# A change to a kernel

A Trainium2 kernel in raw Bass. Each change is traced through the code before it is run; then its result is given, and at the end why.

## The inputs

From the reference program:

~~~python
D_MODEL = 1024
BATCH = 1
SEQ = 4096
DEPTH = 1
CHUNK = 64
HEAD_DIM = 64
A_HEADS = 8
A_LEFT_CHUNKS = 8
A_BAND = (A_LEFT_CHUNKS + 1) * CHUNK
REL_CLIP = 128
B_HEADS = 8
B_KV_HEADS = 2
WINDOW = 128
B_LEFT_CHUNKS = WINDOW // CHUNK - 1
ROPE_THETA = 500000.0
ROT_DIM = HEAD_DIM // 4
D_A = A_HEADS * HEAD_DIM
D_B = B_HEADS * HEAD_DIM
D_BKV = B_KV_HEADS * HEAD_DIM
D_MIX = D_A + D_B
IN_SPLITS = (D_A, D_A, D_A, D_A, D_B, D_BKV, D_BKV, D_B)
D_IN = sum(IN_SPLITS)
PLE_DIM = 256
DN_ALPHA = (2 * DEPTH) ** 0.25
DN_BETA = (8 * DEPTH) ** -0.25
LN_EPS = 1e-5
kernel_name = "hybrid_chunked_relbias_swa_sink_deepnorm"
_drawn_inputs = setup_inputs
def setup_inputs(seed: int = 0) -> dict:
    key = jax.random.key(seed)
    ks = jax.random.split(key, 12)
    f32 = jnp.float32
    x = jax.random.normal(ks[0], (BATCH, SEQ, D_MODEL), f32)
    p = jax.random.normal(ks[1], (DEPTH, BATCH, SEQ, PLE_DIM), f32)
    positions = jnp.broadcast_to(jnp.arange(SEQ, dtype=jnp.int32)[None, :], (BATCH, SEQ))
    col_scales = (1.0, 1.0, DN_BETA, 1.0, 1.0, 1.0, DN_BETA, 1.0)
    col_scale = jnp.concatenate([jnp.full((n,), sc, f32) for n, sc in zip(IN_SPLITS, col_scales)])
    w_in = jax.random.normal(ks[2], (DEPTH, D_MODEL, D_IN), f32) * (D_MODEL ** -0.5) * col_scale
    rel_bias = jax.random.normal(ks[3], (DEPTH, A_HEADS, 2 * REL_CLIP + 1), f32) * 0.1
    sinks = jax.random.normal(ks[4], (DEPTH, B_HEADS), f32) * 0.5
    w_out = jax.random.normal(ks[5], (DEPTH, D_MIX, D_MODEL), f32) * (D_MIX ** -0.5) * DN_BETA
    ln_g = 1.0 + 0.02 * jax.random.normal(ks[6], (DEPTH, D_MODEL), f32)
    ln_b = 0.02 * jax.random.normal(ks[7], (DEPTH, D_MODEL), f32)
    w_ple_proj = jax.random.normal(ks[8], (DEPTH, PLE_DIM, D_MODEL), f32) * (PLE_DIM ** -0.5)
    w_ple_gate = jax.random.normal(ks[9], (DEPTH, D_MODEL, D_MODEL), f32) * (D_MODEL ** -0.5)
    return {"x": x, "p": p, "positions": positions, "w_in": w_in, "rel_bias": rel_bias,
            "sinks": sinks, "w_out": w_out, "ln_g": ln_g, "ln_b": ln_b,
            "w_ple_proj": w_ple_proj, "w_ple_gate": w_ple_gate}
def setup_inputs(seed=0):
    import zlib
    import numpy as np
    out = dict(_drawn_inputs(seed))
    spreads = {}
    factors = {'rel_bias': 22.336, 'sinks': 31.967, 'w_out': 2.887, 'ln_g': 7.508, 'ln_b': 7.858}
    for name, (base, spread) in spreads.items():
        noise = np.random.default_rng([zlib.crc32(name.encode()), seed]).standard_normal(out[name].shape)
        drawn = base * np.exp(spread * noise) if base else spread * noise
        out[name] = __import__('jax').numpy.asarray(drawn.astype(out[name].dtype))
    for name, factor in factors.items():
        out[name] = (out[name] * factor).astype(out[name].dtype)
    return out
~~~

## The kernel

This version passes the check below. Parts that the changes do not touch are left out, as marked.

~~~python
import numpy as np
import concourse.bass as bass
from concourse import mybir
from contextlib import ExitStack
D_MODEL, SEQ, CHUNK, HEAD = 1024, 4096, 64, 64
A_HEADS, A_LEFT, REL_CLIP = 8, 8, 128
B_HEADS, B_KV = 8, 2
THETA, ROT = 500000.0, 16
PLE = 256
LN_EPS = 1e-5
ALPHA = 2.0 ** 0.25
SCALE = HEAD ** -0.5
MASKED = -1e30
P = 128
KT = D_MODEL // P
TB = 512
HALF = SEQ // 2
JB = HALF // TB
D_A, D_B, D_KV = A_HEADS * HEAD, B_HEADS * HEAD, B_KV * HEAD
COL_QK, COL_G, COL_BQ, COL_BK, COL_BV, COL_AV = 0, 1024, 2048, 2560, 2688, 2816
D_IN = COL_AV + D_A
PW = 256
PANELS = 14
UNITS = 104
ROW_BK, ROW_BV = 1024, 1152
ROWS = 1280
NT = SEQ // P
BAND = A_LEFT // 2 + 1
NBW = BAND * P
QUADS = SEQ // TB
PARTS = 8
PART = NT // PARTS
QSLOTS = 4
RING = 4
PT_SLOTS = 4
A_TURN = 2 * NT
A_QUADS = A_TURN // 4
A_DRAIN = 8
B_HALF = SEQ // 2
B_UNITS = B_HALF // (4 * CHUNK)
B_ALL = B_HEADS * B_UNITS
DRAIN_STRIPS = 7
DRAIN_LOADS = 4
STRIPS = 7
B_DRAIN = 9
X_CHUNKS = 4 * JB
X_RING = 3
ALPHA32 = float(np.float32(ALPHA))
def b_unit(u):
    kv, half, i = u // (4 * B_UNITS), u // (2 * B_UNITS) % 2, u // 2 % B_UNITS
    return 2 * kv + u % 2, half, i
def a_unit(turn, i, lag):
    v = i - lag
    if v >= A_TURN or (v < 0 and isinstance(turn, int) and turn == 0):
        return None
    return A_TURN * turn + v, v % A_TURN // NT, v % NT
def build(nc, xT, x, pT, pos, w_in, rel_rev, sinks, w_out, w_gate, w_ple, ln_g, ln_b, rope_const, out):
    f32, f32r, i32 = mybir.dt.float32, mybir.dt.float32r, mybir.dt.int32
    ALU, ACT, AX = mybir.AluOpType, mybir.ActivationFunctionType, mybir.AxisListType
    ctx = ExitStack()
    with ctx:
        def sem(name):
            return ctx.enter_context(nc.semaphore(name))
        def scratch(name, shape):
            return nc.dram_tensor(name, shape, f32, kind="Internal").ap()
# ... lines 66 to 75 left out
        psum = ctx.enter_context(nc.psum_tensor("psum", [P, 8, 512], f32))
        ident = ctx.enter_context(nc.sbuf_tensor("ident", [P, P], f32))
        sink_sb = ctx.enter_context(nc.sbuf_tensor("sink_sb", [P, 2, 4], f32))
        small = ctx.enter_context(nc.sbuf_tensor("small", [P, 64], f32))
        credit = ctx.enter_context(nc.sbuf_tensor("credit", [P, 8], f32))
        a_sum = ctx.enter_context(nc.sbuf_tensor("a_sum", [P, 2, NT], f32))
        a_recip = ctx.enter_context(nc.sbuf_tensor("a_recip", [P, A_HEADS * NT], f32))
        def a_low(r):
            return small[:, r:r + 1]
        stage = ExitStack()
        def sb(name, shape, dt=f32):
            return stage.enter_context(nc.sbuf_tensor(name, shape, dt))
# ... lines 88 to 128 left out
        strip = above.enter_context(nc.sbuf_tensor("strip", [P, STRIPS, D_MODEL], f32))
# ... lines 130 to 169 left out
        bexp_done, bden_step, bnormed = sem("bexp_done"), sem("bden_step"), sem("bnormed")
        bprobsT_done, bprobsT_hi, bprobsT_split = sem("bprobsT_done"), sem("bprobsT_hi"), sem("bprobsT_split")
        bv_done = sem("bv_done")
        bv_ready = sem("bv_ready")
        bvalues_done, by_low_ready, by_summed = sem("bvalues_done"), sem("by_low_ready"), sem("by_summed")
        by_gated = sem("by_gated")
        bgate_loaded = [sem(f"bgate_loaded{i}") for i in range(2)]
        by_stored = [sem(f"by_stored{i}") for i in range(2)]
        cw_loaded = [sem(f"cw_loaded{i}") for i in range(STRIPS)]
        cw_hi_done, cw_split = sem("cw_hi_done"), sem("cw_split")
        ln_loaded = sem("ln_loaded")
        y_two_loaded, y_loaded, g_loaded, p_loaded = ([sem(f"{n}_loaded{i}") for i in range(2)]
                                                      for n in ("y_two", "y", "g", "p"))
        r_loaded = sem("r_loaded")
        y_joined, g_scaled, y_ready = sem("y_joined"), sem("g_scaled"), sem("y_ready")
        xn_loaded = sem("xn_loaded")
        y_hi_done, y_split = sem("y_hi_done"), sem("y_split")
        p_hi_done, p_split = sem("p_hi_done"), sem("p_split")
        mix_done, h_done = sem("mix_done"), sem("h_done")
        hT_done, hT_hi_done, hT_split = sem("hT_done"), sem("hT_hi_done"), sem("hT_split")
        ple_done, gate_done, sig_done = sem("ple_done"), sem("gate_done"), sem("sig_done")
        ple_gated, h2_done = sem("ple_gated"), sem("h2_done")
        ln_step, normalized, scaled = sem("ln_step"), sem("normalized"), sem("scaled")
        shifted = sem("shifted")
        last_scaled, last_shifted = sem("last_scaled"), sem("last_shifted")
        inverse_done, root_done = sem("inverse_done"), sem("root_done")
        out_stored = [sem(f"out_stored{i}") for i in range(3)]
        def split_after(r, units):
            return range(2 * r, 2 * r + 2) if units == 4 and r < 2 else range(r, r + 1) if units == 8 and r < 4 else ()
        def x_after(r):
            return range(2 * (r - 1), 2 * r + (2 if r == 7 else 0)) if r > 0 else ()
        def wait_head(eng, turn, s, t):
            if isinstance(turn, int) and turn == 0 and s == 0:
                if t % PART == 0:
                    eng.wait_ge(first_loaded[t // PART], 16 * (9 if t == 0 else 7))
            elif t == 0:
                eng.wait_ge(job_loaded[s], 144 * (turn + s))
        block = ctx.enter_context(nc.Block())
        @block.sync
        def _(sp):
            for sm in (*unit_stored, *bq_stored, *by_stored, *out_stored):
                sp.sem_inc(sm, 16)
            for sm in y_stored:
                sp.sem_inc(sm, 32)
            def load_panel(col, width):
                sp.dma_start(w_raw[:, :, 0:width],
                             w_in[:, bass.ds(col, width)].rearrange("(k p) n -> p k n", p=P)).then_inc(w_loaded, 16)
            load_panel(COL_QK, PW)
            def store_unit(unit, slot, dst, n=2):
                sp.wait_ge(acc_free, unit + 9)
                src = stage_out[:, slot, 0:n, :]
                if n == 1:
                    src = stage_out[:, slot, 0, :]
                sp.dma_start(dst, src).then_inc(unit_stored[slot], 16)
            def load_x_piece(half, c):
                j, kp = c // 4, c % 4
                sp.wait_ge(x_split, half * X_CHUNKS + max(c - X_RING + 1, 0) + 2)
                sp.dma_start(x_raw[:, c % X_RING, :, :],
                             xT[2 * kp * P:2 * kp * P + 2 * P, half * HALF + j * TB:half * HALF + j * TB + TB]
                             .rearrange("(k p) t -> p k t", p=P)).then_inc(x_loaded[c % X_RING], 16)
            def load_bias(head, s, done):
                for r0, n in ((0, 192), (64, 256)):
                    sp.dma_start(bias[r0:r0 + 64, s, NBW - 256:NBW - 256 + n],
                                 bias_q_d[bass.ds(head * P + r0, 64), 0:n]).then_inc(done, 16)
            def load_job(head, s, piece, done, t0=0, t1=NT):
                cols = slice(t0 * P, t1 * P)
                if piece < 4:
                    dst, c, r0 = ((aq_hi, 0, 0), (aq_hi, 0, HEAD), (aq_lo, 1, 0), (aq_lo, 1, HEAD))[piece]
                    sp.dma_start(dst[r0:r0 + HEAD, s, cols].bitcast(f32), qk_d[c, bass.ds(head * HEAD, HEAD), cols]
                                 ).then_inc(done, 16)
                elif piece < 6:
                    c = piece - 4
                    sp.dma_start(ak[c * HEAD:c * HEAD + HEAD, s, cols].bitcast(f32),
                                 qk_d[c, bass.ds(D_A + head * HEAD, HEAD), cols]).then_inc(done, 16)
                else:
                    sp.dma_start(av[:, s, t0:t1, :].bitcast(f32),
                                 v_d[cols, bass.ds(head, 1), :, :].rearrange("(t p) h c d -> p t (h c d)", p=P)
                                 ).then_inc(done, 16)
            def first_head(part):
                for piece in range(7):
                    load_job(0, 0, piece, first_loaded[part], part * PART, (part + 1) * PART)
            for half in range(2):
# ... lines 252 to 258 left out
                def next_panel(panel, col, width):
                    sp.wait_ge(w_split, 4 * (half * PANELS + panel))
                    load_panel(col, width)
                def rows(row, j):
                    return qk_d[:, bass.ds(row, P), bass.ds(tok + j * TB, TB)].rearrange("c p t -> p c t")
                with sp.Fori(0, 2) as it:
# ... lines 265 to 276 left out
                def load_trig(n):
                    j = n % JB
                    earlier = 0 if n < 2 else 2 * (n - 1) if n <= 9 else n + 7
                    sp.wait_ge(rope_done, half * 20 + earlier + 1)
                    for r0 in (0, HEAD):
                        sp.dma_start(trig[r0:r0 + ROT, j % 2, :, :],
                                     trig_d[:, :, bass.ds(tok + j * TB, TB)].rearrange("c r t -> r c t")
                                     ).then_inc(trig_loaded[j % 2], 16)
# ... lines 285 to 292 left out
                for w in range(2):
# ... lines 294 to 297 left out
                    for j in range(JB):
                        for c in range(2):
                            sp.wait_ge(acc_free, base + 64 + 8 * w + 2 * j + c + 9)
                            for hd, stored in ((0, unit_stored), (1, bq_stored)):
                                sp.dma_start(
                                    bq_d[2 * w + c, :, bass.ds(half * JB + j, 1), :, :, hd, :]
                                    .rearrange("d b c n q -> d (b c n) q"),
                                    stage_out[hd * HEAD:hd * HEAD + HEAD, c, :, :]
                                    .rearrange("d c (n q) -> d (c n) q", q=CHUNK)).then_inc(stored[c], 16)
                        load_trig(4 * w + j + 2)
                next_panel(11, COL_BV, P)
# ... lines 309 to 344 left out
            def load_bq(group, block, which):
                pair, s, _ = b_unit(2 * B_UNITS * group)
                for c in range(2):
                    sp.dma_start(bq[c * HEAD:c * HEAD + HEAD, which, block * 2 * TB:(block + 1) * 2 * TB].bitcast(f32),
                                 bq_d[pair + which, :, s * JB + block, c, :, :, :].rearrange("d n h q -> d (n h q)")
                                 ).then_inc(bq_loaded[block], 16)
            def kv_rows(row, kv, s, c):
                lo_tok, c0, n = (0, CHUNK, B_HALF) if s == 0 else (B_HALF - CHUNK, 0, B_HALF + CHUNK)
                return slice(c0, c0 + n), qk_d[c, row + kv * HEAD:row + kv * HEAD + HEAD, lo_tok:lo_tok + n]
            def load_bk(kv, s, parts=(0, 1)):
                for dst, c in ((bk_hi, 0), (bk_lo, 1)):
                    if c not in parts:
                        continue
                    cols, src = kv_rows(ROW_BK, kv, s, c)
                    for r0 in (0, HEAD):
                        sp.dma_start(dst[r0:r0 + HEAD, s, cols].bitcast(f32), src).then_inc(bk_loaded[s], 16)
            def load_bv(kv, s):
                for c in range(2):
                    cols, src = kv_rows(ROW_BV, kv, s, c)
                    sp.dma_start(bvt[c * HEAD:c * HEAD + HEAD, s, cols], src).then_inc(bv_loaded[s], 16)
            def stage_a(it, load_next):
                for s in range(2):
# ... lines 367 to 369 left out
                    for q in range(QUADS):
# ... lines 371 to 375 left out
                        if q == 0 and more:
                            load_job(head + 1, 1 - s, 4, job_loaded[1 - s])
                            load_job(head + 1, 1 - s, 5, job_loaded[1 - s])
                        if q == 1 and more:
                            load_job(head + 1, 1 - s, 6, job_loaded[1 - s])
                        if q == QUADS - 2 and load_next:
# ... lines 382 to 384 left out
                        if q == QUADS - 1 and load_next:
                            load_job(head + 2, s, 2, job_loaded[s])
                            load_job(head + 2, s, 3, job_loaded[s])
                            load_bias(head + 2, s, job_loaded[s])
                        if not more:
                            if q < JB:
                                load_bq(0, q, 0)
# ... lines 392 to 407 left out
            load_bias(1, 1, job_loaded[1])
            with sp.Fori(0, 3) as it:
                stage_a(it, True)
            stage_a(3, False)
            for stored in y_stored:
                sp.wait_ge(stored, 32 * (A_HEADS * QUADS // QSLOTS + 1))
            sp.wait_ge(recipT_copied, 1)
            sp.dma_start(ra_d.rearrange("a h (t q) -> (a h t) q", q=P).rearrange("(b j) q -> j b q", j=P), recip_t[:, :, :]
                         ).then_inc(recip_stored, 16)
            def gated_rows(t, row, u):
                pair, s, i = b_unit(u)
                t0 = s * B_HALF + i * 4 * CHUNK
                return (t[row + pair * P:row + pair * P + P, t0:t0 + 4 * CHUNK].rearrange("(h d) t -> d h t", h=2))
            def load_bgate(u):
                sp.wait_ge(by_gated, u + 1)
                sp.dma_start(g_b[:, u % 2, :, :], gated_rows(g_d, D_A, u)).then_inc(bgate_loaded[u % 2], 16)
# ... lines 424 to 427 left out
                      + [w_ple[k * P:k * P + P, :] for k in range(2)])
            def load_strip(n):
                sp.dma_start(strip[:, n % STRIPS, :], strips[n]).then_inc(cw_loaded[n % STRIPS], 16)
            def load_tile(t, s):
                cols = bass.ds(t * P, P)
                sp.dma_start(y_two[:, s, :, :], ya_d[:, :, :, :, cols].rearrange("k c h d t -> (h d) (k c) t")
                             ).then_inc(y_two_loaded[s], 16)
                sp.dma_start(g_c[:, s, :, :], g_d[0:D_A, cols].rearrange("(k p) t -> p k t", p=P)
                             ).then_inc(g_loaded[s], 16)
                sp.wait_ge(g_scaled, t)
                for hd in range(2):
                    sp.dma_start(r_c[hd * HEAD:hd * HEAD + HEAD, :, :],
                                 ra_d[:, hd, cols].unsqueeze(0).to_broadcast([HEAD, KT // 2, P])).then_inc(r_loaded, 16)
                sp.dma_start(y_raw[:, s, KT // 2:KT, :], yb_d[:, cols].rearrange("(k p) t -> p k t", p=P)
                             ).then_inc(y_loaded[s], 16)
                if not isinstance(t, int):
                    load_p(t, s)
            def load_p(t, s):
                sp.dma_start(p_raw[:, s, :, :], pT[:, bass.ds(t * P, P)].rearrange("(k p) t -> p k t", p=P)
                             ).then_inc(p_loaded[s], 16)
            def load_x(t, slot):
                sp.dma_start(h[slot][:, :], x[bass.ds(t * P, P), :]).then_inc(xn_loaded, 16)
            def more_strips(n0, count):
                for n in range(n0, n0 + count):
                    sp.wait_ge(cw_split, n - STRIPS + 1)
                    load_strip(n)
            GROUP = 2 * B_UNITS
            strip_steps = [step for step in range(5 * B_ALL // 8, B_ALL) if step % 4 in (1, 2)][:STRIPS]
            for step in range(B_ALL + B_DRAIN - 1):
                group, since = step // GROUP, step % GROUP
                if step % 4 == 3 and group + 1 < 4:
                    sp.wait_ge(bscores_done, step + 1)
                    load_bq(group + 1, since // 4, 0)
                if step % 4 == 0 and 0 < step < 3 * GROUP + 1:
                    load_bq((step - 1) // GROUP + 1, (step - 1) % GROUP // 4, 1)
                if group in (1, 2) and since in (1, 2):
                    load_bk(1, group - 1, (since - 1,))
# ... lines 465 to 472 left out
                if u == B_ALL - 3:
                    sp.wait_ge(bvalues_done, B_ALL)
                    for stored in by_stored:
                        sp.wait_ge(stored, 16 * (3 * GROUP // 2 + 1))
                    load_tile(0, 0)
                if u == B_ALL - 2:
                    more_strips(STRIPS + DRAIN_LOADS, 2)
# ... lines 480 to 486 left out
                if STRIPS <= n < STRIPS + DRAIN_LOADS:
                    more_strips(n, 1)
            def store_out(t, slot, done=None):
                sp.wait_ge(done or shifted, 1 if done else t + 1)
                sp.dma_start(out[bass.ds(t * P, P), :], h[slot][:, :]).then_inc(out_stored[slot], 16)
            load_x(0, 0)
            more_strips(STRIPS + DRAIN_LOADS + 2, 1)
            load_tile(1, 1)
            more_strips(STRIPS + DRAIN_LOADS + 3, len(strips) - STRIPS - DRAIN_LOADS - 3)
            sp.wait_ge(by_stored[0], 16 * 33)
            sp.wait_ge(by_stored[1], 16 * 33)
            sp.sem_inc(b_over, 1)
            for t in range(2):
                load_p(t, t)
            sp.wait_ge(cw_split, len(strips))
            for dst, src in ((lng, ln_g), (lnb, ln_b)):
                sp.dma_start(dst[:, :], bass.AP(tensor=src.tensor, offset=0, ap=[[0, P], [1, D_MODEL]])
                             ).then_inc(ln_loaded, 16)
            def stage_c(t, i, stored, more=True):
                slot = (i + 1) % 3
                if stored is not None:
                    sp.wait_ge(out_stored[slot], stored + 16)
                load_x(t + 1, slot)
                if more:
                    sp.wait_ge(p_split, t + 1)
                    load_tile(t + 2, i % 2)
                store_out(t, i % 3)
            with sp.Fori(0, 5) as it:
                for i in range(6):
                    stage_c(6 * it + i, i, 16 * (2 * it + (i + 1) // 3))
            stage_c(30, 0, 16 * 10, False)
            store_out(31, 1, last_shifted)
            for slot, count in ((0, 11), (1, 11), (2, 10)):
                sp.wait_ge(out_stored[slot], 16 * count + 16)
        @block.gpsimd
        def _(pool):
            pool.memset(ident[:, :], 0.0).then_inc(setup_step, 1)
            pool.wait_ge(setup_step, 1)
            pool.affine_select(out=ident[:, :], in_=ident[:, :], compare_op=ALU.not_equal, fill=1.0, base=0,
                               pattern=[[-1, P]], channel_multiplier=1).then_inc(ident_ready, 1)
            pool.dma_start(rope_c[:, :], rope_const).then_inc(consts_loaded, 16)
            for g in range(SEQ // TB):
                pool.dma_start(work[ROT * g:ROT * g + ROT, 0, :].bitcast(i32),
                               bass.AP(tensor=pos.tensor, offset=TB * g, ap=[[0, ROT], [1, TB]])
                               ).then_inc(consts_loaded, 16)
            for hd in range(2):
                pool.dma_start(sink_sb[64 * hd:64 * hd + 64, 0, :],
                               bass.AP(tensor=sinks.tensor, offset=4 * hd, ap=[[0, 64], [1, 4]]),
                               ).then_inc(consts_loaded, 16)
            pool.wait_ge(setup, 3)
# ... lines 537 to 541 left out
            pool.memset(credit[:, 1:2], 0.0).then_inc(by_gated, 2)
            with pool.Fori(0, 32) as it:
                for s in range(2):
                    pool.wait_ge(by_summed, 2 * it + s + 4)
                    pool.wait_ge(bgate_loaded[s], 16 * it + 16)
                    yb = y_b[:, s, :, :, :].rearrange("p h c q -> p (h c q)")
                    pool.tensor_tensor(yb, yb, g_b[:, s, :, :].rearrange("p h t -> p (h t)"),
                                       ALU.mult).then_inc(by_gated, 1)
            def y_tile(t, s, first=False):
                two = y_two[:, s, :, :].rearrange("p (k c) t -> p k c t", c=2)
                pool.wait_ge(y_two_loaded[s], 8 * (t - s) + 16)
                if not first:
                    pool.wait_ge(y_split, t - 1)
                pool.tensor_tensor(y_raw[:, s, 0:KT // 2, :], two[:, :, 0, :], two[:, :, 1, :], ALU.add).then_inc(y_joined, 1)
                pool.wait_ge(g_loaded[s], 8 * (t - s) + 16)
                pool.wait_ge(r_loaded, 32 * t + 32)
                pool.tensor_tensor(g_c[:, s, :, :], g_c[:, s, :, :], r_c[:, :, :], ALU.mult).then_inc(g_scaled, 1)
                pool.wait_ge(y_joined, t + 1)
                pool.wait_ge(g_scaled, t + 1)
                pool.tensor_tensor(y_raw[:, s, 0:KT // 2, :], y_raw[:, s, 0:KT // 2, :], g_c[:, s, :, :], ALU.mult
                                   ).then_inc(y_ready, 1)
            def scale_shift(t, slot):
                pool.wait_ge(normalized, t + 1)
                pool.tensor_tensor(h[slot][:, :], h[slot][:, :], lng[:, :], ALU.mult).then_inc(scaled, 1)
                pool.wait_ge(scaled, t + 1)
                pool.tensor_tensor(h[slot][:, :], h[slot][:, :], lnb[:, :], ALU.add).then_inc(shifted, 1)
            y_tile(0, 0, True)
            y_tile(1, 1, True)
            pool.wait_ge(ln_loaded, 32)
            with pool.Fori(0, 5) as it:
                for i in range(6):
                    y_tile(6 * it + i + 2, i % 2)
# ... lines 574 to 576 left out
        def _(act):
            act.sem_inc(sig_done, 1)
            def split_w(panel, i, slot, width=PW):
                if i == 0:
                    act.wait_ge(w_loaded, 16 * (panel + 1))
                act.activation(w_hi[:, slot, 2 * i:2 * i + 2, 0:width], w_raw[:, 2 * i:2 * i + 2, 0:width],
                               ACT.Copy).then_inc(w_hi_done, 1)
            def split_x(half, c):
                slot = c % X_RING
                in_half = len(range(slot, X_CHUNKS, X_RING))
                act.wait_ge(x_loaded[slot], 16 * (half * in_half + c // X_RING + 1))
                act.activation(x_hi[:, 2 * (c % 4):2 * (c % 4) + 2, (c // 4) * TB:(c // 4) * TB + TB],
                               x_raw[:, slot, :, :], ACT.Copy).then_inc(x_hi_done, 1)
            for i in range(4):
                split_w(0, i, 0)
            for half in range(2):
# ... lines 593 to 600 left out
                def before(unit, slot):
                    act.wait_ge(acc_done, unit + 1)
                    act.wait_ge(unit_stored[slot], 8 * unit - 8 * slot + 16)
                def split_unit(unit, r):
                    before(unit, r % 2)
                    act.activation(stage_out[:, r % 2, 0, :].bitcast(f32r), psum[:, r % 8, :],
                                   ACT.Copy).then_inc(unit_act, 1)
                def panel(w, slot, units, next_width, unit_fn, last=False):
                    for r in range(units):
                        unit_fn(r)
                        for i in split_after(r, units):
                            if not last or half == 0:
                                split_w(pbase + w + 1, i, 1 - slot, next_width)
                        if last and half == 0:
                            for c in x_after(r):
                                split_x(1, c)
                with act.Fori(0, 2) as it:
                    for s in range(2):
                        def fn(r):
                            split_unit(base + 16 * it + 8 * s + r, r)
# ... lines 621 to 623 left out
                        def fn(r):
                            unit = base + 32 + 16 * it + 8 * s + r
                            act.wait_ge(acc_done, unit + 1)
                            act.wait_ge(acc_free, unit + 7)
                            act.activation(work[:, r % 2, :], psum[:, r % 8, :], ACT.Sigmoid).then_inc(unit_act, 1)
                        panel(4 + 2 * it + s, s, 8, PW, fn)
                def rope_unit(unit, n, bank, slot):
                    rope = half * 20 + n
                    act.wait_ge(acc_done, unit + 1)
                    act.wait_ge(acc_free, unit + 7)
                    act.activation(work[:, slot, :], psum[:, bank, :], ACT.Copy).then_inc(rope_row, 1)
                    act.wait_ge(rope_done, rope + 2)
                    act.wait_ge(unit_stored[slot], 8 * unit - 8 * slot + 16)
                    act.wait_ge(bq_stored[slot], half * 128 + 8 * (min(n, 16 + slot) - slot) + 16)
                    act.activation(stage_out[:, slot, 0, :].bitcast(f32r), work[:, slot, :],
                                   ACT.Copy).then_inc(unit_act, 1)
# ... lines 640 to 643 left out
                def bv(r):
                    before(base + 84 + r, r % 2)
                    act.activation(stage_out[:, r % 2, 0, :].bitcast(f32r), psum[:, 4 + r, :],
                                   ACT.Copy).then_inc(unit_act, 1)
                panel(11, 1, 4, PW, bv)
                for w in range(2):
                    def av_unit(r):
                        before(base + 88 + 8 * w + r, r % 2)
                        dst = stage_out[:, r % 2, :, :].bitcast(f32r).rearrange("p t (h c d) -> p (t h) c d", c=2, d=HEAD)
                        act.activation(dst[:, :, 0, :], psum[:, r % 8, :].rearrange("p (h d) -> p h d", d=HEAD),
                                       ACT.Copy).then_inc(unit_act, 1)
# ... lines 655 to 719 left out
            def strip_hi(n):
                dst, k = strips[n]
                act.wait_ge(cw_loaded[n % STRIPS], 16 * (n // STRIPS + 1))
                if n == KT:
                    act.wait_ge(bv_done, B_ALL // 2)
                act.activation(dst[:, k, :], strip[:, n % STRIPS, :], ACT.Copy).then_inc(cw_hi_done, 1)
            for step in range(B_ALL + B_DRAIN):
                b_step(step)
                if B_ALL <= step < B_ALL + DRAIN_STRIPS:
                    strip_hi(step - B_ALL)
            def y_tile_hi(t, s, first=False):
                act.wait_ge(y_loaded[s], 8 * (t - s) + 16)
                act.wait_ge(y_ready, t + 1)
                if not first:
                    act.wait_ge(mix_done, t)
                act.activation(y_hi[:, :, :], y_raw[:, s, :, :], ACT.Copy).then_inc(y_hi_done, 1)
            def p_tile_hi(t, s, first=False):
                act.wait_ge(p_loaded[s], 8 * (t - s) + 16)
                if not first:
                    act.wait_ge(ple_done, t - 1)
                act.activation(p_hi[:, s, :, :], p_raw[:, s, :, :], ACT.Copy).then_inc(p_hi_done, 1)
            def hT_tile_hi(t):
                act.wait_ge(hT_done, t + 1)
                act.activation(hT_hi[:, :, :].rearrange("p k t -> p (k t)"),
                               psum[:, 2:4, :].rearrange("p a b -> p (a b)"), ACT.Copy).then_inc(hT_hi_done, 1)
            def sigmoid(t):
                act.wait_ge(gate_done, t + 1)
                act.wait_ge(h2_done, t + 1)
                act.activation(sg[:, :], psum[:, 4:6, :].rearrange("p a b -> p (a b)"), ACT.Sigmoid).then_inc(sig_done, 1)
            def root(t):
                act.wait_ge(inverse_done, t + 1)
                act.activation(small[:, 15:16], small[:, 14:15], ACT.Sqrt).then_inc(root_done, 1)
# ... lines 752 to 776 left out
        def _(dve):
# ... lines 778 to 786 left out
            def split_w(panel, i, slot, width=PW):
                dve.wait_ge(w_hi_done, 4 * panel + i + 1)
                dve.tensor_tensor(w_lo[:, slot, 2 * i:2 * i + 2, 0:width], w_raw[:, 2 * i:2 * i + 2, 0:width],
                                  w_hi[:, slot, 2 * i:2 * i + 2, 0:width].bitcast(f32), ALU.subtract).then_inc(w_split, 1)
            step = [0]
            def chain(ins):
                step[0] += 1
                ins.then_inc(ln_step, 1)
                dve.wait_ge(ln_step, step[0])
            def tables():
# ... lines 797 to 808 left out
                ROUND = 12582912.0
# ... lines 810 to 815 left out
                PI = 3.1415925
# ... lines 817 to 819 left out
                chain(dve.tensor_scalar(swap[:, 0, :], swap[:, 0, :], -2.0, 1.0, ALU.mult, ALU.add))
                dve.tensor_scalar(swap[:, 1, :], swap[:, 1, :], rope_c[:, 1:2], None, ALU.mult).then_inc(setup, 1)
            for i in range(4):
                split_w(0, i, 0)
            def split_x(half, c):
                dve.wait_ge(x_hi_done, half * 16 + c + 1)
                at = (slice(None), slice(2 * (c % 4), 2 * (c % 4) + 2), slice((c // 4) * TB, (c // 4) * TB + TB))
                dve.tensor_tensor(x_lo[at], x_raw[:, c % X_RING, :, :], x_hi[at].bitcast(f32), ALU.subtract
                                  ).then_inc(x_split, 1)
            for half in range(2):
# ... lines 830 to 835 left out
                def split_unit(unit, bank, slot):
                    dve.wait_ge(unit_act, unit + 1)
                    dve.tensor_tensor(stage_out[:, slot, 1, :].bitcast(f32r), psum[:, bank, :],
                                      stage_out[:, slot, 0, :], ALU.subtract).then_inc(acc_free, 1)
                def panel(w, slot, units, next_width, unit_fn, last=False):
                    for r in range(units):
                        unit_fn(r)
                        for i in split_after(r, units):
                            if not last or half == 0:
                                split_w(pbase + w + 1, i, 1 - slot, next_width)
                        if last and half == 0:
                            for c in x_after(r):
                                split_x(1, c)
                with dve.Fori(0, 2) as it:
                    for s in range(2):
                        def fn(r):
                            split_unit(base + 16 * it + 8 * s + r, r, r % 2)
# ... lines 853 to 856 left out
                        def fn(r):
                            unit = base + 32 + 16 * it + 8 * s + r
                            dve.wait_ge(unit_act, unit + 1)
                            dve.wait_ge(unit_stored[r % 2], 8 * unit - 8 * (r % 2) + 16)
                            dve.tensor_tensor(stage_out[:, r % 2, 0, :], psum[:, r % 8, :], work[:, r % 2, :],
                                              ALU.mult).then_inc(acc_free, 1)
# ... lines 863 to 891 left out
                    def av_unit(r):
                        dve.wait_ge(unit_act, base + 88 + 8 * w + r + 1)
                        dst = stage_out[:, r % 2, :, :].rearrange("p t (h c d) -> p (t h) c d", c=2, d=HEAD)
                        dve.tensor_tensor(dst[:, :, 1, :].bitcast(f32r),
                                          psum[:, r % 8, :].rearrange("p (h d) -> p h d", d=HEAD),
                                          dst[:, :, 0, :], ALU.subtract).then_inc(acc_free, 1)
                    panel(12 + w, w, 8, PW, av_unit, w == 1)
            CHAINED = step[0]
# ... lines 900 to 990 left out
            def strip_lo(n):
                hi, lo, k = strips[n]
                dve.wait_ge(cw_hi_done, n + 1)
                dve.tensor_tensor(lo[:, k, :], strip[:, n % STRIPS, :], hi[:, k, :].bitcast(f32),
                                  ALU.subtract).then_inc(cw_split, 1)
            for step in range(B_ALL + B_DRAIN):
                b_step(step)
                if B_ALL <= step < B_ALL + DRAIN_STRIPS:
                    strip_lo(step - B_ALL)
            LN0 = CHAINED + 6
            LN_STEPS = 8
            def y_tile_lo(t, s):
                dve.wait_ge(y_hi_done, t + 1)
                dve.tensor_tensor(y_lo[:, :, :], y_raw[:, s, :, :], y_hi[:, :, :].bitcast(f32), ALU.subtract
                                  ).then_inc(y_split, 1)
            def p_tile_lo(t, s):
                dve.wait_ge(p_hi_done, t + 1)
                dve.tensor_tensor(p_lo[:, s, :, :], p_raw[:, s, :, :], p_hi[:, s, :, :].bitcast(f32),
                                  ALU.subtract).then_inc(p_split, 1)
            def residual(t, slot):
                dve.wait_ge(xn_loaded, 16 * t + 16)
                dve.wait_ge(mix_done, t + 1)
                dve.scalar_tensor_tensor(h[slot][:, :], h[slot][:, :], ALPHA32,
                                         psum[:, 0:2, :].rearrange("p a b -> p (a b)"), ALU.mult, ALU.add
                                         ).then_inc(h_done, 1)
            def hT_tile_lo(t):
                dve.wait_ge(hT_hi_done, t + 1)
                dve.tensor_tensor(hT_lo[:, :, :].rearrange("p k t -> p (k t)"),
                                  psum[:, 2:4, :].rearrange("p a b -> p (a b)"),
                                  hT_hi[:, :, :].rearrange("p k t -> p (k t)").bitcast(f32),
                                  ALU.subtract).then_inc(hT_split, 1)
            def layer_norm(t, slot):
                hs = h[slot][:, :]
                dve.wait_ge(ple_done, t + 1)
                dve.wait_ge(sig_done, t + 2)
                dve.tensor_tensor(sg[:, :], sg[:, :], psum[:, 6:8, :].rearrange("p a b -> p (a b)"),
                                  ALU.mult).then_inc(ple_gated, 1)
                dve.wait_ge(ple_gated, t + 2)
                dve.tensor_tensor(hs, hs, sg[:, :], ALU.add).then_inc(h2_done, 1)
                dve.wait_ge(h2_done, t + 2)
                dve.bn_stats(small[:, 0:6], hs[:, 0:512]).then_inc(ln_step, 1)
                dve.bn_stats(small[:, 6:12], hs[:, 512:1024]).then_inc(ln_step, 1)
                dve.wait_ge(ln_step, LN0 + LN_STEPS * t + 2)
                dve.memset(credit[:, 7:8], 0.0)
                dve.bn_aggr(small[:, 12:14], small[:, 0:12]).then_inc(ln_step, 1)
                dve.wait_ge(ln_step, LN0 + LN_STEPS * t + 3)
                var, inv, root, tmp = (small[:, c:c + 1] for c in (13, 14, 15, 16))
                dve.tensor_scalar(var, var, LN_EPS, None, ALU.add).then_inc(ln_step, 1)
                dve.wait_ge(ln_step, LN0 + LN_STEPS * t + 4)
                dve.reciprocal(inv, var).then_inc(inverse_done, 1)
                dve.wait_ge(root_done, t + 1)
                dve.tensor_tensor(tmp, root, root, ALU.mult).then_inc(ln_step, 1)
                dve.wait_ge(ln_step, LN0 + LN_STEPS * t + 5)
                dve.tensor_tensor(tmp, tmp, var, ALU.mult).then_inc(ln_step, 1)
                dve.wait_ge(ln_step, LN0 + LN_STEPS * t + 6)
                dve.tensor_scalar(tmp, tmp, -0.5, 1.5, ALU.mult, ALU.add).then_inc(ln_step, 1)
                dve.wait_ge(ln_step, LN0 + LN_STEPS * t + 7)
                dve.tensor_tensor(tmp, tmp, root, ALU.mult).then_inc(ln_step, 1)
                dve.wait_ge(ln_step, LN0 + LN_STEPS * t + 8)
                dve.tensor_scalar(hs, hs, small[:, 12:13], tmp, ALU.subtract, ALU.mult).then_inc(normalized, 1)
            dve.wait_ge(by_summed, B_ALL + 3)
            y_tile_lo(0, 0)
            for n in range(DRAIN_STRIPS, 14):
                strip_lo(n)
            dve.wait_ge(cw_split, 14)
            residual(0, 0)
            y_tile_lo(1, 1)
            for n in range(14, len(strips)):
                strip_lo(n)
            p_tile_lo(0, 0)
            p_tile_lo(1, 1)
            dve.wait_ge(cw_split, len(strips))
            hT_tile_lo(0)
            def c_step(t, i, s):
                y_tile_lo(t + 2, s)
                p_tile_lo(t + 2, s)
                residual(t + 1, (i + 1) % 3)
                hT_tile_lo(t + 1)
                layer_norm(t, i % 3)
            with dve.Fori(0, 5) as it:
                for i in range(6):
                    c_step(6 * it + i, i, i % 2)
            residual(31, 1)
            hT_tile_lo(31)
            layer_norm(30, 0)
            layer_norm(31, 1)
            dve.wait_ge(ln_loaded, 32)
            dve.wait_ge(normalized, NT)
            dve.tensor_tensor(h[1][:, :], h[1][:, :], lng[:, :], ALU.mult).then_inc(last_scaled, 1)
            dve.wait_ge(last_scaled, 1)
            dve.tensor_tensor(h[1][:, :], h[1][:, :], lnb[:, :], ALU.add).then_inc(last_shifted, 1)
        @block.tensor
        def _(pe):
            def mm(dst, lhs, rhs, start, stop):
                return pe.matmul(dst, lhs, rhs, start=start, stop=stop)
            for half in range(2):
                base = half * UNITS
                pbase = half * PANELS
                def unit(number, bank, slot, c, j):
                    pe.wait_ge(acc_free, number + 1)
                    for k in range(KT):
                        wh, wl = (w[:, slot, k, c * P:c * P + P] for w in (w_hi, w_lo))
                        xh, xl = (t[:, k, j * TB:j * TB + TB] for t in (x_hi, x_lo))
                        mm(psum[:, bank, :], wh, xh, k == 0, False)
                        mm(psum[:, bank, :], wh, xl, False, False)
                        last = mm(psum[:, bank, :], wl, xh, False, k == KT - 1)
                    last.then_inc(acc_done, 1)
                with pe.Fori(0, 5) as it:
                    for s in range(2):
                        pe.wait_ge(w_split, 4 * (pbase + 2 * it + s + 1))
# ... lines 1101 to 1108 left out
                for w in range(2):
                    pe.wait_ge(w_split, 4 * (pbase + 13 + w))
                    for r in range(8):
                        pe.wait_ge(acc_free, base + 88 + 8 * w + r + 1)
                        for tt in range(2):
                            tok = (2 * r + tt) * P
                            dst = psum[:, r, tt * PW:tt * PW + PW]
                            for k in range(KT):
                                xh, xl = (t[:, k, tok:tok + P] for t in (x_hi, x_lo))
                                wh, wl = (t[:, w, k, :] for t in (w_hi, w_lo))
                                mm(dst, xh, wh, k == 0, False)
                                mm(dst, xh, wl, False, False)
                                last = mm(dst, xl, wh, False, k == KT - 1)
                        last.then_inc(acc_done, 1)
            pe.wait_ge(ident_ready, 1)
            def a_scores(u, s, t):
                n = min(BAND, t + 1)
                w = n * P // 2
                k0 = (t + 1 - n) * P
                pe.wait_ge(scores_used, u + 1)
                for q in (aq_hi, aq_lo):
                    for a in range(2):
                        last = mm(psum[:, a, 0:w], q[:, s, t * P:t * P + P], ak[:, s, k0 + a * w:k0 + a * w + w],
                                  q is aq_hi, q is aq_lo)
                last.then_inc(scores_done, 1)
            def a_transpose(u, t):
                n = min(BAND, t + 1)
                e = t % 2
                pe.wait_ge(exp_done, u + 1)
                pe.wait_ge(probsT_split, u + 1)
                for j in range(n):
                    b = 2 + 2 * e + j // 4
                    last = pe.transpose(psum[:, b, (j % 4) * P:(j % 4) * P + P],
                                        prob[:, t % RING, NBW - (n - j) * P:NBW - (n - j - 1) * P], ident[:, :])
                last.then_inc(probsT_done, 1)
# ... lines 1144 to 1218 left out
            def b_transpose(u):
                pe.wait_ge(bnormed, u + 1)
                if u >= 2:
                    pe.wait_ge(bprobsT_split, u - 1)
                for c in range(4):
                    last = pe.transpose(psum[:, 2 + u % 2, c * P:c * P + P], prob_b[:, u % 4, c, :], ident[:, :])
                last.then_inc(bprobsT_done, 1)
            def b_values(u):
                pe.wait_ge(bprobsT_split, u + 1)
                v = u // 2
                pe.wait_ge(bv_ready, v + 1)
                pe.wait_ge(by_summed, u + 1)
                for c in range(4):
                    for pt in (ptb_hi, ptb_lo):
                        last = mm(psum[:, 4 + u % 3, c * P:c * P + P], v_b[:, v % 4, c, :], pt[:, u % 4, c, :],
                                  pt is ptb_hi, pt is ptb_lo)
                last.then_inc(bvalues_done, 1)
            pe.wait_ge(bden_step, 3)
            pe.wait_ge(recipT_copied, 1)
            for step in range(-1, B_ALL + B_DRAIN):
                for fn, lag in ((b_values, 6), (b_transpose, 3), (b_v, 3), (b_scores, -1)):
                    if 0 <= step - lag < B_ALL:
                        fn(step - lag)
            def product(bank, l_hi, l_lo, r_hi, r_lo, kts, split0=None):
                for n in range(2):
                    cols = slice(n * 512, n * 512 + 512)
                    dst = psum[:, bank + n, :]
                    for k in range(kts):
                        if split0 is not None and n == 0:
                            pe.wait_ge(cw_split, split0 + k + 1)
                        mm(dst, l_hi[:, k, :], r_hi[:, k, cols], k == 0, False)
                        mm(dst, l_hi[:, k, :], r_lo[:, k, cols], False, False)
                        last = mm(dst, l_lo[:, k, :], r_hi[:, k, cols], False, k == kts - 1)
                return last
            def mix(t, split0=None):
                pe.wait_ge(y_split, t + 1)
                if split0 is None:
                    pe.wait_ge(h_done, t)
                product(0, y_hi, y_lo, wo_hi, wo_lo, KT, split0).then_inc(mix_done, 1)
            def ple(t, s):
                pe.wait_ge(p_split, t + 1)
                pe.wait_ge(ple_gated, t + 1)
                product(6, p_hi[:, s, :, :], p_lo[:, s, :, :], wp_hi, wp_lo, 2).then_inc(ple_done, 1)
            def gate(t):
                pe.wait_ge(hT_split, t + 1)
                pe.wait_ge(sig_done, t + 1)
                product(4, hT_hi, hT_lo, wg_hi, wg_lo, KT).then_inc(gate_done, 1)
            def transpose_h(t, slot):
                pe.wait_ge(h_done, t + 1)
                for k in range(KT):
                    last = pe.transpose(psum[:, 2 + k // 4, (k % 4) * P:(k % 4) * P + P], h[slot][:, k * P:k * P + P],
                                        ident[:, :])
                last.then_inc(hT_done, 1)
# ... lines 1272 to 1287 left out
def _rope_const():
    half = ROT // 2
    inv = np.float32(THETA) ** (-np.arange(half, dtype=np.float32) / np.float32(half))
    c = np.zeros((P, 2), np.float32)
    r = np.arange(P) % ROT
    c[:, 0] = inv[r % half]
    c[:, 1] = np.where(r < half, -1.0, 1.0)
    return c
def kernel(x, p, positions, w_in, rel_bias, sinks, w_out, ln_g, ln_b, w_ple_proj, w_ple_gate):
# ... lines 1297 to 1318 left out
    aps = {n: nc.dram_tensor("in_" + n, list(a.shape), mybir.dt.from_np(a.dtype), kind="ExternalInput").ap()
           for n, a in arrays.items()}
    out = nc.dram_tensor("out", [SEQ, D_MODEL], mybir.dt.float32, kind="ExternalOutput").ap()
# ... lines 1322 to 1325 left out
~~~

## The check

Each version is built for the chip and then run in the instruction-level simulator with its race detector on. The run must end, and the outputs must be finite and agree with the reference within bounds. A version can fail by a data race, a semaphore race, a deadlock, NaN or inf, wrong values, a read of memory that it has not written, or a refusal by the build. The simulator fills memory that was never written with NaN and refuses most reads of bytes that still belong to an earlier tile.

## Change 1, to the kernel above

~~~diff
--- before.py
+++ after.py
@@ -182,7 +182,7 @@
                                                       for n in ("y_two", "y", "g", "p"))
         r_loaded = sem("r_loaded")
         y_joined, g_scaled, y_ready = sem("y_joined"), sem("g_scaled"), sem("y_ready")
-        xn_loaded = sem("xn_loaded")
+        xn_loaded = [sem(f"xn_loaded{i}") for i in range(3)]
         y_hi_done, y_split = sem("y_hi_done"), sem("y_split")
         p_hi_done, p_split = sem("p_hi_done"), sem("p_split")
         mix_done, h_done = sem("mix_done"), sem("h_done")
@@ -440,13 +440,11 @@
                                  ra_d[:, hd, cols].unsqueeze(0).to_broadcast([HEAD, KT // 2, P])).then_inc(r_loaded, 16)
                 sp.dma_start(y_raw[:, s, KT // 2:KT, :], yb_d[:, cols].rearrange("(k p) t -> p k t", p=P)
                              ).then_inc(y_loaded[s], 16)
-                if not isinstance(t, int):
-                    load_p(t, s)
             def load_p(t, s):
                 sp.dma_start(p_raw[:, s, :, :], pT[:, bass.ds(t * P, P)].rearrange("(k p) t -> p k t", p=P)
                              ).then_inc(p_loaded[s], 16)
             def load_x(t, slot):
-                sp.dma_start(h[slot][:, :], x[bass.ds(t * P, P), :]).then_inc(xn_loaded, 16)
+                sp.dma_start(h[slot][:, :], x[bass.ds(t * P, P), :]).then_inc(xn_loaded[slot], 16)
             def more_strips(n0, count):
                 for n in range(n0, n0 + count):
                     sp.wait_ge(cw_split, n - STRIPS + 1)
@@ -502,19 +500,32 @@
             for dst, src in ((lng, ln_g), (lnb, ln_b)):
                 sp.dma_start(dst[:, :], bass.AP(tensor=src.tensor, offset=0, ap=[[0, P], [1, D_MODEL]])
                              ).then_inc(ln_loaded, 16)
-            def stage_c(t, i, stored, more=True):
-                slot = (i + 1) % 3
-                if stored is not None:
-                    sp.wait_ge(out_stored[slot], stored + 16)
-                load_x(t + 1, slot)
-                if more:
-                    sp.wait_ge(p_split, t + 1)
-                    load_tile(t + 2, i % 2)
+            def next_tile(t, s):
+                sp.wait_ge(y_joined, t - 1)
+                sp.wait_ge(y_ready, t - 1)
+                sp.wait_ge(y_split, t - 1)
+                sp.wait_ge(p_split, t - 1)
+                load_tile(t, s)
+                load_p(t, s)
+            def stage_c(t, i, stored, tiles=True, rows=True):
+                slot = (i + 2) % 3
+                if tiles:
+                    next_tile(t + 3, (i + 1) % 2)
+                if rows:
+                    if stored is not None:
+                        sp.wait_ge(out_stored[slot], stored + 16)
+                    load_x(t + 2, slot)
                 store_out(t, i % 3)
-            with sp.Fori(0, 5) as it:
+            load_x(1, 1)
+            next_tile(2, 0)
+            stage_c(0, 0, None)
+            for i in range(1, 6):
+                stage_c(i, i, 16 * ((i + 2) // 3 - 1))
+            with sp.Fori(1, 4) as it:
                 for i in range(6):
-                    stage_c(6 * it + i, i, 16 * (2 * it + (i + 1) // 3))
-            stage_c(30, 0, 16 * 10, False)
+                    stage_c(6 * it + i, i, 16 * (2 * it + (i + 2) // 3 - 1))
+            for t in range(24, 31):
+                stage_c(t, t % 6, 16 * ((t + 2) // 3 - 1), t + 3 < 32, t + 2 < 32)
             store_out(31, 1, last_shifted)
             for slot, count in ((0, 11), (1, 11), (2, 10)):
                 sp.wait_ge(out_stored[slot], 16 * count + 16)
@@ -1007,8 +1018,8 @@
                 dve.wait_ge(p_hi_done, t + 1)
                 dve.tensor_tensor(p_lo[:, s, :, :], p_raw[:, s, :, :], p_hi[:, s, :, :].bitcast(f32),
                                   ALU.subtract).then_inc(p_split, 1)
-            def residual(t, slot):
-                dve.wait_ge(xn_loaded, 16 * t + 16)
+            def residual(t, slot, turn):
+                dve.wait_ge(xn_loaded[slot], 16 * turn + 16)
                 dve.wait_ge(mix_done, t + 1)
                 dve.scalar_tensor_tensor(h[slot][:, :], h[slot][:, :], ALPHA32,
                                          psum[:, 0:2, :].rearrange("p a b -> p (a b)"), ALU.mult, ALU.add
@@ -1053,7 +1064,7 @@
             for n in range(DRAIN_STRIPS, 14):
                 strip_lo(n)
             dve.wait_ge(cw_split, 14)
-            residual(0, 0)
+            residual(0, 0, 0)
             y_tile_lo(1, 1)
             for n in range(14, len(strips)):
                 strip_lo(n)
@@ -1061,16 +1072,16 @@
             p_tile_lo(1, 1)
             dve.wait_ge(cw_split, len(strips))
             hT_tile_lo(0)
-            def c_step(t, i, s):
+            def c_step(t, i, s, turn):
                 y_tile_lo(t + 2, s)
                 p_tile_lo(t + 2, s)
-                residual(t + 1, (i + 1) % 3)
+                residual(t + 1, (i + 1) % 3, turn)
                 hT_tile_lo(t + 1)
                 layer_norm(t, i % 3)
             with dve.Fori(0, 5) as it:
                 for i in range(6):
-                    c_step(6 * it + i, i, i % 2)
-            residual(31, 1)
+                    c_step(6 * it + i, i, i % 2, 2 * it + (i + 1) // 3)
+            residual(31, 1, 10)
             hT_tile_lo(31)
             layer_norm(30, 0)
             layer_norm(31, 1)
~~~

### Trace

1. The hunks, in order.
 - `xn_loaded` changes from one semaphore to three, one per `h` slot.
 - `load_tile` loses its conditional `load_p`. `load_x` increments `xn_loaded[slot]`.
 - On SP, `next_tile` is new (waits on `y_joined`, `y_ready`, `y_split`, `p_split`). It writes `y_two`, `g_c`, `r_c`, the upper half of `y_raw`, and `p_raw`. `stage_c` now fetches tile t+3 and x rows t+2. The loop is peeled into t=0, 1..5, `Fori(1, 4)`, 24..30, with new `out_stored` counts.
 - `residual` takes `turn` and waits on `xn_loaded[slot]`. `residual(0, 0, 0)`, `c_step` and `residual(31, 1, 10)` pass it.
 No tile, bank or shape grows; two more semaphores appear.

2. Are the `residual` counts right? `c_step` passes `2 * it + (i + 1) // 3`, which is (t+1)//3 for tile t+1.
 - Tile 1: slot 1, wait 16, one load.
 - Tile 3: slot 0, turn 1, wait 32, second load of slot 0.
 - Tile 18 (it=2, i=5): slot 0, turn 6, wait 112, seventh load.
 - Tile 31: slot 1, turn 10, wait 176, the eleventh of tiles 1, 4, ..., 31.
 All match. Splitting the semaphore is needed, since x of t+1 and t+2 may now be in flight together. The Trainium skill's page on DMA states that a shared count can be filled by a later DMA's early increments. Per-slot counts avoid that here.

3. Does every tile and row get fetched once?
 - Tiles: 0 and 1 before, 2 by `next_tile(2, 0)`, then t+3 for t=0..28 gives 3..31.
 - Rows: 0 before, 1 by `load_x(1, 1)`, then t+2 for t=0..29 gives 2..31.
 - `Fori(1, 4)` covers t=6..23, and the tail covers 24..30.
 - Slot of tile t+3 is `(i + 1) % 2`, and row slot is `(i + 2) % 3`: t=29 has i=5, slot 1, which is 31%3.
 - `load_p` runs explicitly for 0 and 1, then in each `next_tile`, so tiles 2..31 get it once.
 Coverage is complete.

4. Does `next_tile(t, s)` free its slot buffers? The previous owner is tile t-2.
 - `y_joined >= t-1` means `y_two` of tile t-2 has been read.
 - `y_ready >= t-1` means `g_c` of t-2 was read by the last multiply.
 - `y_split >= t-1` means `y_raw` of t-2 was read by VectorE, which itself waited for `y_hi_done`.
 - `p_split >= t-1` does the same for `p_raw`.
 - `r_c` is single: `sp.wait_ge(g_scaled, t)` covers tile t-1.
 For `next_tile(3, 1)` the values are 2, 2, 2, 2 and 3. The consumers behind those values have met the earlier load counts, so the two-slot load semaphores have no two unwaited loads. This closes.

5. Can the earlier fetch deadlock? At t=0, `next_tile(3, 1)` needs `p_split >= 2`, given by `p_tile_lo(1, 1)` before the VectorE loop, and `g_scaled >= 3`, given by GpSimd's `y_tile(2)`. That needs tile 2, already issued, `y_split >= 1`, and `ln_loaded` 32, also issued.
 At a middle t=10, tile 13 needs `g_scaled >= 13`, from `y_tile(12)`. Tile 12 was issued in stage 9. GpSimd may first have to finish the shift of tile 9, which needs VectorE's `layer_norm(9)`, preceded by `residual(10)`. Row 10 was issued in stage 8. No printed wait needs a later SP instruction. The GpSimd loop's tail and the last ScalarE and TensorE loops are left out; the printed lines show no cycle. At t=29, only rows are fetched; at t=30, nothing is.

6. Does the early `load_x(2, 2)` touch live bytes? Slot 2 has no earlier row. It is issued after the `cw_split` wait for all strips and after `b_over`, as row 1 was. Where `h` lies in memory is left out, so no finding rests on it.

7. Does `load_x(t + 2, slot)` wait for the store that last reads that slot? Row t+2 replaces tile t-1 in `h[(t + 2) % 3]`. The store is `sp.dma_start(out[bass.ds(t * P, P), :], h[slot][:, :]).then_inc(out_stored[slot], 16)`.
 Each `out_stored` starts at 16: `for sm in (*unit_stored, *bq_stored, *by_stored, *out_stored): sp.sem_inc(sm, 16)`.
 So after n completed stores the value is 16+16n. Prior stores of the slot number (t+2)//3. The needed value is 16+16*((t+2)//3).
 The code passes `16 * ((i + 2) // 3 - 1)` and waits for that plus 16, which is 16*((t+2)//3).
 - t=1: row 3, slot 0. Needed 32 (store of tile 0). Waited 16, true from the initial increment.
 - t=2: row 4, slot 1. Needed 32, waited 16.
 - t=4: row 6, slot 0. Needed 48, waited 32.
 - t=10: row 12, slot 0. Needed 80, waited 64.
 - t=29: row 31, slot 1. Needed 176, waited 160.
 The count is one store short every time.
 The removed form confirms the convention: at its t=2, row 3 waited `16 * ((2 + 1) // 3) + 16` = 32. The final waits also agree: slot 0 waits 16*11+16, eleven stores plus the initial 16.

8. Does another wait cover the store of tile 0 before row 3 is written? SP's sequence is: `store_out(0, 0)` after `shifted >= 1`; then stage 1: `next_tile(4, 0)` with `y_joined`, `y_ready`, `y_split`, `p_split >= 3` and `g_scaled >= 4`; then the empty `out_stored[0] >= 16`; then `load_x(3, 0)`.
 The printed waits there count tiles 2 and 3 through GpSimd, ScalarE and VectorE. Tiles 2 and 3 were fetched before the store was issued, and every printed wait on `out_stored` is on SP, so the waits in between carry nothing about the store's completion. They take time, but give no ordering edge.

9. Could queue order serve instead? Both DMAs are issued from SP, each with 128 partitions. The Trainium skill's DMA page states that within one queue of one engine descriptors start in order, and that when a later one completes an earlier one has finished reading. That makes corruption of this write-after-read less likely on silicon. The same section says the ordering an author has is the completion semaphore. The store's read of `h[0]` and the load's write to it have no semaphore edge, so a check of edges sees two unordered accesses to the same SBUF bytes. How the detector treats one queue is not printed; a queue-based exemption remains a small chance.

10. Is there a further fault on the same semaphore? By stage 4, stores of tiles 0 and 3 both count on `out_stored[0]`, and no earlier wait on it counted store 0. Unless something else orders the two stores, the wait for 32 can then be filled by a mix of both stores' increments. That would be a semaphore ambiguity, but it would arise after the overlap on `h[0]` at stage 1.

11. Weighing: tile fetching, counts of `xn_loaded` and liveness hold as printed. The missing edge in `load_x(3, 0)` is present on every schedule, because its wait is met by the initial 16. It comes first; the possible mixed count on `out_stored` follows. Values might even come out right, so wrong values rank lower. The forecast is a data race on `h[0]` between the store of tile 0 and the load of row 3.

Verdict before the run: it fails with a data race (chance of passing: 7 in 100).

### Result

The version passed the check. It also gave the right result on a Trainium2 chip.

## Why change 1 passed

A near version failed with a semaphore race:

~~~text
SemaphoreRace: DVE (I-8665) waits for semaphore $204 xn_loaded >= 48, which can be met by SP (I-2008) (incremented it to 48) and also by SP (I-2023) (incremented it to 64): on hardware the wait may pass after either.
~~~

From that version to this one:

~~~diff
--- before.py
+++ after.py
@@ -183,5 +183,5 @@
         r_loaded = sem("r_loaded")
         y_joined, g_scaled, y_ready = sem("y_joined"), sem("g_scaled"), sem("y_ready")
-        xn_loaded = sem("xn_loaded")
+        xn_loaded = [sem(f"xn_loaded{i}") for i in range(3)]
         y_hi_done, y_split = sem("y_hi_done"), sem("y_split")
         p_hi_done, p_split = sem("p_hi_done"), sem("p_split")
@@ -445,5 +445,5 @@
                              ).then_inc(p_loaded[s], 16)
             def load_x(t, slot):
-                sp.dma_start(h[slot][:, :], x[bass.ds(t * P, P), :]).then_inc(xn_loaded, 16)
+                sp.dma_start(h[slot][:, :], x[bass.ds(t * P, P), :]).then_inc(xn_loaded[slot], 16)
             def more_strips(n0, count):
                 for n in range(n0, n0 + count):
@@ -1019,6 +1019,6 @@
                 dve.tensor_tensor(p_lo[:, s, :, :], p_raw[:, s, :, :], p_hi[:, s, :, :].bitcast(f32),
                                   ALU.subtract).then_inc(p_split, 1)
-            def residual(t, slot):
-                dve.wait_ge(xn_loaded, 16 * t + 16)
+            def residual(t, slot, turn):
+                dve.wait_ge(xn_loaded[slot], 16 * turn + 16)
                 dve.wait_ge(mix_done, t + 1)
                 dve.scalar_tensor_tensor(h[slot][:, :], h[slot][:, :], ALPHA32,
@@ -1065,5 +1065,5 @@
                 strip_lo(n)
             dve.wait_ge(cw_split, 14)
-            residual(0, 0)
+            residual(0, 0, 0)
             y_tile_lo(1, 1)
             for n in range(14, len(strips)):
@@ -1073,14 +1073,14 @@
             dve.wait_ge(cw_split, len(strips))
             hT_tile_lo(0)
-            def c_step(t, i, s):
+            def c_step(t, i, s, turn):
                 y_tile_lo(t + 2, s)
                 p_tile_lo(t + 2, s)
-                residual(t + 1, (i + 1) % 3)
+                residual(t + 1, (i + 1) % 3, turn)
                 hT_tile_lo(t + 1)
                 layer_norm(t, i % 3)
             with dve.Fori(0, 5) as it:
                 for i in range(6):
-                    c_step(6 * it + i, i, i % 2)
-            residual(31, 1)
+                    c_step(6 * it + i, i, i % 2, 2 * it + (i + 1) // 3)
+            residual(31, 1, 10)
             hT_tile_lo(31)
             layer_norm(30, 0)
~~~

The easiest break was the x-row count once two rows may be in flight. In the near version `residual(2, ...)` waited on `xn_loaded >= 48`. Row 2's load brings the count to 48 and row 3's to 64, and stage 1 can issue row 3 before VectorE has passed that wait. That matches the message's two SP increments. The wait races when an increment that it did not count is ordered neither after the wait nor after the increments that it counted.

Now rows 2 and 3 count on `xn_loaded[2]` and `xn_loaded[0]`. Two loads of one slot are three rows apart. `load_x(t + 3, ...)` is issued in stage t+1, after `store_out(t, i % 3)` waited for `shifted` to reach t+1, so the earlier `residual` wait has passed. The turns agree: row 3 waits 32, row 18 waits 112, row 31 waits 176.

The `out_stored` wait remains one store short: row 3 waits 16, while store 0 raises the count to 32. The likely protection is the SP queue. Store and load move the same 128-partition `h` tile, and the DMA skill page says that within one queue of one SDMA engine descriptors start in order and the earlier one has finished reading when the later completes. Only write-after-read is needed here. The message does not state how the checker treats this.

The trace in hindsight. Steps 9 and 11 went wrong. Step 9 cited the read-order guarantee, then ruled that "a check of edges sees two unordered accesses". It named a queue-based exemption but gave it only a small chance, and so took the write-after-read between two SP DMAs to need a semaphore edge in the checker. The code shows `out[bass.ds(t * P, P), :]` reading `h[slot]` and `load_x` later writing the same full tile from the same issuer. The skill page's warning concerns a later DMA that reads what an earlier one writes.

Step 10 raised a possible mixed count on `out_stored[0]`. The arithmetic stands: stage 4 waits for 32, and stores 0 and 3 raise the count to 32 and 48. The passing version has this pattern, yet the checker reported nothing. An increment that the wait did not count is safe when it is ordered after the wait or after the increments that the wait counted; the output does not show which order the checker found for store 3. Step 7's count is correct, but a short count was taken for a missing order. Step 2 correctly closed the near version's fault.

To carry over. When a prefetch goes one row deeper, give each slot its own load semaphore and recount the turns. Where a slot's store wait falls short, check whether store and reload share issuer, tile and partition split, since the DMA page, within one queue of one engine, has an earlier descriptor's read finished when a later one completes, but not its write. The ordering that page gives an author is still the completion semaphore.
